# A change to a kernel

A Trainium2 kernel in raw Bass. Each change is traced through the code before it is run; then its result is given, and at the end why.

## The inputs

From the reference program:

~~~python
D_MODEL = 1024
BATCH = 1
SEQ = 256
DEPTH = 1
MEM_LEN = 256
HEAD_DIM = 64
LRU_WIDTH = D_MODEL // 2
LRU_BLOCKS = 8
LRU_BLOCK_W = LRU_WIDTH // LRU_BLOCKS
CONV_W = 4
LRU_C = 8.0
MOBA_HEADS = 4
MOBA_WIDTH = MOBA_HEADS * HEAD_DIM
MOBA_BLOCK = 256
MOBA_TOPK = 3
Q_CHUNK = 128
MEM_HEADS = 4
MEM_WIDTH = MEM_HEADS * HEAD_DIM
MIX_WIDTH = LRU_WIDTH + MOBA_WIDTH + MEM_WIDTH
IN_WIDTH = 2 * LRU_WIDTH + 3 * MOBA_WIDTH + MEM_WIDTH
D_FF = ((8 * D_MODEL // 3 + 127) // 128) * 128
NORM_EPS = 1e-6
DEPTH_2 = 2
CONV_DIM = 512
CONV_WIDTH = 3
NSA_HEADS = 8
NSA_GROUPS = 2
HEADS_PER_GROUP = NSA_HEADS // NSA_GROUPS
ROT_DIM = HEAD_DIM // 4
ROPE_THETA = 500000.0
CMP_BLOCK = 32
CMP_STRIDE = 16
CMP_HIDDEN = 256
SLC_BLOCK = 64
N_SELECT = 16
WINDOW = 512
MEM_HEAD_DIM = 128
D_FF_2 = 2816
Q_BLOCK = 128
EPS = 1e-6
NEG = -1e30
BIG = 1e30
MIX_IN = 3 * CONV_DIM + NSA_HEADS * HEAD_DIM + 6 * NSA_GROUPS * HEAD_DIM + 3 * NSA_HEADS + MEM_HEADS * MEM_HEAD_DIM + 3 * D_MODEL
def setup_inputs(seed=0):
    out = dict(first_inputs(seed))
    for name, value in second_inputs(seed + 1).items():
        if name != "x":
            out[name + "_2"] = value
    return out
def setup_inputs(seed=0):
    import zlib
    import numpy as np
    out = dict(_drawn_inputs(seed))
    spreads = {}
    factors = {'ffn1_norm': 3.093,
     'mix_norm': 3.153,
     'mem_norm': 8.0,
     'lru_a_b': 55.08,
     'lru_x_b': 46.236,
     'moba_q_norm': 8.0,
     'moba_k_norm': 8.0,
     'mem_q_norm': 8.0,
     'mem_k_norm': 8.0,
     'ffn2_norm': 10.843,
     'mem_norm_2': 39.869,
     'cmp_pos_k_2': 64.0,
     'cmp_k_b1_2': 200.0,
     'cmp_v_b1_2': 200.0,
     'lru_conv_b': 4.967,
     'ffn1_norm_pre_2': 38.467,
     'ffn1_norm_post_2': 55.275,
     'mix_norm_post_2': 30.786,
     'cmp_pos_v_2': 8.0,
     'cmp_k_w1_2': 8.0,
     'cmp_k_w2_2': 8.0,
     'cmp_v_w1_2': 8.0,
     'cmp_v_w2_2': 8.0,
     'w_branch_nsa_2': 6.361,
     'ffn2_norm_pre_2': 44.349,
     'ffn2_norm_post_2': 64.0,
     'conv_w_2': 4.635,
     'w_branch_conv_2': 4.719}
    for name, (base, spread) in spreads.items():
        noise = np.random.default_rng([zlib.crc32(name.encode()), seed]).standard_normal(out[name].shape)
        drawn = base * np.exp(spread * noise) if base else spread * noise
        out[name] = __import__('jax').numpy.asarray(drawn.astype(out[name].dtype))
    for name, factor in factors.items():
        out[name] = (out[name] * factor).astype(out[name].dtype)
    return out
~~~

## The kernel

This version passes the check below. Parts that the changes do not touch are left out, as marked.

~~~python
from contextlib import ExitStack
import numpy as np
import concourse.bass as bass
from concourse import mybir
F32 = mybir.dt.float32
F32R = mybir.dt.float32r
I32 = mybir.dt.int32
ALU = mybir.AluOpType
ACT = mybir.ActivationFunctionType
AX_X = mybir.AxisListType.X
P = 128
T = 256
TT = T // P
D = 1024
KD = D // P
# ... lines 16 to 22 left out
HD = 64
MEM_HD = 128
LRU_TILES = 4
# ... lines 26 to 28 left out
CMP_BLOCK, CMP_STRIDE = 32, 16
N_CMP = T // CMP_STRIDE - 1
CMP_HIDDEN = 256
CMP_PAIRS = CMP_BLOCK // 2
GROUPS = 2
NSA_HEADS = 8
GATES = 3 * NSA_HEADS
ROT = 8
ROPE_THETA = 500000.0
UNIT = 2048
# ... lines 39 to 44 left out
B1_LRU_X, B1_QK, B1_VC, B1_LRU_G, B1_OUT = B1_MEM + 2, B1_MEM + 4, B1_MEM + 6, B1_MEM + 8, B1_MEM + 10
# ... lines 46 to 50 left out
L_KV, L_Q, L_KVS, L_QMEM, L_STEPS = L_CONV + 6, L_CONV + 7, L_CONV + 9, L_CONV + 11, L_CONV + 13
L_MERGE = [L_STEPS + k for k in (0, 3, 6, 7)] + [L_STEPS + k for k in range(8, 16)]
L_CMP = (L_STEPS + 1, L_STEPS + 4)
# ... lines 54 to 61 left out
F1_LRU_G = (16, 17)
F1_HEADS = {"q": 12, "k": 13, "mem_k": 14, "mem_q": 15}
F_MEMK, F_MEMV, F_CONV, F_KV, F_GATE, F_Q, F_GATE_T, F_KVS, F_QMEM, F_PLAIN = 0, 2, 4, 10, 11, 12, 14, 15, (17, 20), 18
F_MERGE = [21, 24, 29, 32] + list(range(34, 42))
F_CMP, F_HID, F_ROT, F_KCVC, F_FILLS = (22, 27), (26, 31), (23, 25, 28, 30), 33, 42
assert F1_FILLS % 3 == 0 and F_FILLS % 3 == 0
# ... lines 68 to 86 stand in the diff
    at = 0
    for name, width in widths:
        table[name] = (at, width)
        at += width
    return at
B1P_N = columns(B1P, [("a_w", 512), ("x_w", 512), ("conv_w", 16), ("conv_b", 4), ("a_b", 4), ("x_b", 4),
                      ("lam", 4), ("g_mem", 8), ("g_heads", 4)])
LP_N = columns(LP, [("gate_w", KD * GATES), ("k_w2", 256), ("v_w2", 128), ("k_b1", 2), ("v_b1", 2),
                    ("pos_k", 16), ("pos_v", 16), ("conv_w", 12), ("g_mem", 8)])
CONST = {}
CONST_N = columns(CONST, [("ident", P), ("causal", 384), ("zero", 1), ("cmp_mask", TT * 16),
                          ("cmp_valid", TT), ("inv_freq", ROT)])
ALIBI_N = 4 * 384
class Section:
    def __init__(self, layer=None):
        self.layer = layer
    def at(self, first, per_layer, k):
        return k if self.layer is None else self.layer * per_layer + (first + k)
# ... lines 105 to 110 left out
    def fill(self, f):
        return self.at(F1_FILLS, F_FILLS, f)
def wait(eng, sem, value):
    if not isinstance(value, int) or value > 0:
        eng.wait_ge(sem, value)
class Steps:
    def __init__(self, eng, sem, first, per_layer):
        self.eng, self.sem, self.totals = eng, sem, (first, per_layer)
    def enter(self, sec):
        self.sec, self.n = sec, 0
# ... lines 121 to 131 left out
class Job:
    def __init__(self, q, k, v, bias, scale, keys, causal, m, row, tile, first, last, factor=None):
        self.q, self.k, self.v, self.bias, self.scale = q, k, v, bias, scale
        self.keys, self.causal, self.m, self.row = keys, causal, m, row
        self.tile, self.first, self.last, self.factor = tile, first, last, factor
        self.key_tiles = -(-keys // P)
        self.tile_done = last and (m == P or row > 0)
    def width(self, i):
        return min(self.keys, P * (i + 1)) if self.causal else self.keys
    def rows(self, kt):
        return min(P, self.keys - P * kt)
    def span(self, kt):
        return P * kt if self.causal else 0
    def blocks(self):
        return [(kt, i, T * kt + P * i - self.span(kt))
                for kt in range(self.key_tiles) for i in range(TT) if P * i >= self.span(kt)]
    def pt_width(self):
        return T * self.key_tiles - sum(self.span(kt) for kt in range(self.key_tiles))
def build(nc, stream, b1_params, l_params, pre_in, post_in, x_in, mem1_in, mem2_in, pos_in, const_in, alibi_in, out):
    with ExitStack() as ctx:
# ... lines 152 to 159 left out
        def new(name, shape, dtype=F32):
            return place(name, shape, room(4 * int(np.prod(shape[1:]))), dtype)
        raw = new("raw", [P, RING, UNIT])
        hi = new("hi", [P, RING, UNIT], F32R)
        lo = new("lo", [P, RING, UNIT], F32R)
        x = new("x", [P, TT, D])
        r_scaled = room(8192)
# ... lines 167 to 175 stand in the diff
        memkT = place("memkT", [P, 4, T], r_memk)
        lru_y = place("lru_y", [P, LRU_TILES, T], r_memk)
        memv = new("memv", [P, TT, 512])
        r_big = room(24576)
        mem_in = place("mem_in", [P, TT, D], r_big)
        memT_hi = place("memT_hi", [P, KD, T], r_big + 8192, F32R)
        memT_lo = place("memT_lo", [P, KD, T], r_big + 16384, F32R)
        lru_in = place("lru_in", [P, LRU_TILES, T + CONV_W - 1], r_big)
        lru_xb = place("lru_xb", [P, LRU_TILES, T], r_big + 4160)
        lru_r = place("lru_r", [P, LRU_TILES, T], r_big + 4160 + 4096)
        lru_i = place("lru_i", [P, LRU_TILES, T], r_big + 4160 + 2 * 4096)
        lru_m = place("lru_m", [P, LRU_TILES, T], r_big)
        lru_a = place("lru_a", [P, LRU_TILES, T], r_big + 4160 + 3 * 4096)
# ... lines 189 to 191 left out
        merge = place("merge", [P, 3 * KD * T], r_big)
# ... lines 193 to 209 left out
        qT = place("qT", [P, 4, T], r_qT)
# ... lines 211 to 214 left out
        headT = place("headT", [P, 8, T], r_headT)
# ... lines 216 to 219 left out
        v_sb = new("v_sb", [P, TT, 2, P])
        r_prob = room(4096)
        prob = place("prob", [P, 2, TT, T], r_prob)
# ... lines 223 to 228 left out
        probT = place("probT", [P, 2, 512], r_pT)
# ... lines 230 to 237 left out
        hid = [new(f"hid{c}", [P, 2, GROUPS * N_CMP]) for c in range(2)]
        kcT = new("kcT", [P, GROUPS * N_CMP])
        vc = new("vc", [P, GROUPS, HD])
        gates = new("gates", [P, TT, GATES])
# ... lines 242 to 251 left out
        lam_t = new("lam_t", [P, 7, LRU_TILES])
# ... lines 253 to 261 left out
        ident = cst("ident")
        causal = cst("causal")
        cmp_mask = cst("cmp_mask").rearrange("p (i n) -> p i n", i=TT)
        def psum(name):
            return ctx.enter_context(nc.psum_tensor(name, [P, 4, 512], F32))
        acc = psum("acc")
        work = psum("work")
        def sem(name):
            return ctx.enter_context(nc.semaphore(name))
        landed = [sem(f"landed{s}") for s in range(RING)]
        hi_ready, lo_ready, unit_used = sem("hi_ready"), sem("lo_ready"), sem("unit_used")
        ident_loaded, x_loaded, mem_loaded = sem("ident_loaded"), [sem(f"x_loaded{i}") for i in range(TT)], sem("mem_loaded")
        tables_loaded, half_set = sem("tables_loaded"), sem("half_set")
        sq_ready, pow_asked, pow_ready = sem("sq_ready"), sem("pow_asked"), sem("pow_ready")
        xs_ready, xT_ready = sem("xs_ready"), sem("xT_ready")
        xhi_ready, xlo_ready = sem("xhi_ready"), sem("xlo_ready")
        pre_loaded, post_loaded = sem("pre_loaded"), sem("post_loaded")
        silu_ready, h_ready = sem("silu_ready"), sem("h_ready")
        hThi_ready, hTlo_ready = sem("hThi_ready"), sem("hTlo_ready")
        sum0_ready, sum1_ready = sem("sum0_ready"), sem("sum1_ready")
        ysq_ready, x_ready = sem("ysq_ready"), sem("x_ready")
# ... lines 283 to 289 stand in the diff
                                                      sem("lam_ready"))
        xb_ready, lru_a_ready, m2_ready, mult_ready, lruy_ready, lruhi_ready = (
            sem("xb_ready"), sem("lru_a_ready"), sem("m2_ready"), sem("mult_ready"), sem("lruy_ready"),
            sem("lruhi_ready"))
        lrulo_ready, gelu_ready = sem("lrulo_ready"), sem("gelu_ready")
        gwhi_ready, gwlo_ready = sem("gwhi_ready"), sem("gwlo_ready")
        hi_piece = sem("hi_piece")
        conv_ready, convhi_ready, convlo_ready = sem("conv_ready"), sem("convhi_ready"), sem("convlo_ready")
        rot_ready, cmpx_ready, cmphi_ready, cmplo_ready = (sem("rot_ready"), sem("cmpx_ready"),
                                                           sem("cmphi_ready"), sem("cmplo_ready"))
        br_half, gate_ready = sem("br_half"), sem("gate_ready")
        br_read, merged_ready = sem("br_read"), sem("merged_ready")
        mhi_ready, mlo_ready = sem("mhi_ready"), sem("mlo_ready")
        stored = sem("stored")
# ... lines 304 to 311 stand in the diff
                    return headT[HD * (h % 2):HD * (h % 2) + HD, 2 * kind + h // 2, :]
                made = []
                for h in range(4):
                    made.append(Job(
                        q=lambda i, h=h: head(0, h)[:, P * i:P * i + P], k=lambda n, h=h: head(1, h)[:, 0:n],
                        v=lambda kt, h=h: v_sb[:, kt, h // 2, HD * (h % 2):HD * (h % 2) + HD],
                        bias=lambda i, n, h=h: alibi[:, h, P * i:P * i + n], scale=HD ** -0.5, keys=T,
                        causal=True, m=HD, row=HD * (h % 2), tile=h // 2, first=True, last=True))
                for h in range(4):
                    made.append(Job(
                        q=lambda i, h=h: head(2, h)[:, P * i:P * i + P], k=lambda n, h=h: head(3, h)[:, 0:n],
                        v=lambda kt, h=h: memv[:, kt, T + HD * h:T + HD * h + HD],
                        bias=lambda i, n: cst("zero").to_broadcast([P, n]), scale=HD ** -0.5, keys=T,
                        causal=False, m=HD, row=HD * (h % 2), tile=2 + h // 2, first=True, last=True))
                return made
            made = []
            for h in range(4):
                made.append(Job(
                    q=lambda i, h=h: qmemT[:, h, P * i:P * i + P], k=lambda n, h=h: memkT[:, h, 0:n],
# ... lines 331 to 357 stand in the diff
            b = 2 if t < 4 else 1
            return br_hi[b][:, t % 4, :], br_lo[b][:, t % 4, :]
# ... lines 360 to 383 left out
        def _(sp):
            def load(sec, n, at, trip=0, static=False):
                wait(sp, lo_ready, sec.unit(n - RING + 1) + trip * RING)
# ... lines 387 to 456 left out
        def _(act):
            def split_high(sec, n, trip=0):
                s = n % RING
                wait(act, unit_used, sec.unit(n - RING + 1) + trip * RING)
                act.wait_ge(landed[s], sec.landed(n) + trip * 16)
                nc.scalar.activation(hi[:, s, :], raw[:, s, :], ACT.Copy).then_inc(hi_ready, 1)
            def high_piece(sec, n, begin, end):
                s = n % RING
                if begin == 0:
                    act.wait_ge(unit_used, sec.unit(n - RING + 1))
                    act.wait_ge(landed[s], sec.landed(n))
                nc.scalar.activation(hi[:, s, begin:end], raw[:, s, begin:end], ACT.Copy).then_inc(hi_ready if end == UNIT else hi_piece, 1)
            def load_pre(sec, r):
                row = r if sec.layer is None else sec.layer * 3 + (3 + r)
# ... lines 471 to 485 left out
            def mem_high(sec, r, gain):
                act.wait_ge(xT_ready, sec.at(16, 16, 4 + r + 1))
                for c in range(2):
                    kt = 2 * r + c
                    ins = nc.scalar.activation(memT_hi[:, kt, :], work[:, 2 + r % 2, T * c:T * c + T], ACT.Copy,
                                               scale=gain[:, kt:kt + 1])
                ins.then_inc(xhi_ready, 1)
            def ffn(sec, u0, k, begin=None, mem_gain=None, more=True):
# ... lines 494 to 523 left out
                nc.scalar.activation(hT_last[0].rearrange("p f t -> p (f t)"), h_sb, ACT.Copy).then_inc(hThi_ready, 1)
# ... lines 525 to 542 left out
            def copy_out(bank, dst, func=ACT.Copy):
                nc.scalar.activation(dst, bank, func).then_inc(evac_done, 1)
            def pair(tile, w):
                return tile[:, 2 * w:2 * w + 2, :].rearrange("p c t -> p (c t)")
            def exps(sec, n, job):
                for i in range(TT):
                    act.wait_ge(scored, sec.at(2 * JOBS[0], 2 * JOBS[1], 2 * n + i + 1))
                    p = prob[:, n % 2, i, 0:job.width(i)]
                    nc.scalar.activation(p, p, ACT.Exp, bias=soft[:, n % 2, 0, i:i + 1], scale=-1.0,
# ... lines 552 to 562 stand in the diff
            load_pre(sec, 0)
            act.dma_start(const[:, P:CONST_N], const_in[:, P:CONST_N]).then_inc(tables_loaded, 16)
# ... lines 565 to 593 left out
            nc.scalar.activation(lam_t[:, 1, :], lam_t[:, 0, :], ACT.Exp).then_inc(lam_exp, 1)
            for w in range(2):
                bank = by_unit(sec, F1_LRU_X + w, B1_LRU_X + w)
                nc.scalar.activation(lru_in[:, 2 * w:2 * w + 2, CONV_W - 1:], bank.rearrange("p (c t) -> p c t", c=2),
                                     ACT.Copy).then_inc(evac_done, 1)
# ... lines 599 to 604 left out
            for i in range(TT):
                bank = by_unit(sec, F1_VC + i, B1_VC + 1)
                nc.scalar.activation(v_sb[:, i, :, :].rearrange("p s n -> p (s n)"), bank[:, 0:T], ACT.Copy)
                nc.scalar.activation(heads1[:, i, 8:12, :].rearrange("p h d -> p (h d)"), bank[:, T:2 * T],
                                     ACT.Copy).then_inc(evac_done, 1)
            for w in range(4):
                bank = by_small(sec, F1_GATE + w, S1_GATE + w)
                dst, bias = (lru_r, b1p("a_b")) if w < 2 else (lru_i, b1p("x_b"))
# ... lines 613 to 615 left out
                ins.then_inc(evac_done, 1)
            def head_out(name):
                kind = HEADS[name]
                nc.scalar.activation(pair(headT, kind), by_small(sec, F1_HEADS[name], S1_HEADS[name]), ACT.Copy,
                                     scale=b1p("g_heads")[:, kind:kind + 1]).then_inc(evac_done, 1)
            for name in ("q", "k", "mem_k"):
                head_out(name)
# ... lines 623 to 645 stand in the diff
            act.wait_ge(evac_done, F1_FILLS)
            nc.scalar.activation(lru_g, lru_g, ACT.Gelu_apprx_tanh).then_inc(gelu_ready, 1)
            split_high(sec, B1_OUT + 3)
            act.wait_ge(lruy_ready, 1)
            nc.scalar.activation(mix_hi[:, 0:LRU_TILES, :], lru_y, ACT.Copy).then_inc(lruhi_ready, 1)
            split_high(sec, B1_OUT + 4)
# ... lines 652 to 660 left out
            with act.Fori(0, LAYERS) as layer:
# ... lines 662 to 720 left out
                for c in range(2):
                    nc.scalar.activation(cmp_hi[c], cmp_x[c].rearrange("p m g n -> p m (g n)"), ACT.Copy).then_inc(cmphi_ready, 1)
# ... lines 723 to 731 left out
                def step_work(kind, k):
# ... lines 733 to 739 left out
                    elif kind == "hid":
# ... lines 741 to 744 left out
                        ins.then_inc(evac_done, 1)
                    elif kind == "rot":
                        copy_out(by_small(sec, F_ROT[k], S_ROT[k]), pair(headT, k))
                    else:
                        bank = by_small(sec, F_KCVC, S_KCVC)
                        nc.scalar.activation(kcT, bank[:, 0:GROUPS * N_CMP], ACT.Copy)
                        copy_out(bank[0:N_CMP, T:T + GROUPS * HD], vc[0:N_CMP, :, :].rearrange("p g d -> p (g d)"))
                def sigmoid(b):
                    g = merge[:, KD * T * b:KD * T * (b + 1)]
# ... lines 754 to 785 stand in the diff
                sigmoid(BRANCHES[2])
                for w in range(3, 6):
                    split_high(sec, L_BR + w + 2)
                for c in range(4):
                    act.wait_ge(merged_ready, layer * 4 + c + 1)
                    nc.scalar.activation(pair(merged_hi, c), pair(merged, c), ACT.Copy).then_inc(mhi_ready, 1)
# ... lines 792 to 803 left out
        def _(dve):
# ... lines 805 to 809 left out
            def low_piece(sec, n, begin, end, count):
                s = n % RING
                if end == UNIT:
                    dve.wait_ge(hi_ready, sec.unit(n + 1))
                else:
                    dve.wait_ge(hi_piece, sec.at(*PIECES, count))
                ins = nc.vector.tensor_tensor(lo[:, s, begin:end], raw[:, s, begin:end], hi[:, s, begin:end].bitcast(F32), ALU.subtract)
                if end == UNIT:
                    ins.then_inc(lo_ready, 1)
# ... lines 819 to 916 left out
            def score(sec, n, job):
                dve.wait_ge(qk_ready, sec.at(*JOBS, n + 1))
                nc.vector.memset(soft[:, n % 2, 2, :], 0.0)
# ... lines 920 to 926 stand in the diff
                dve.wait_ge(exp_ready, sec.at(2 * JOBS[0], 2 * JOBS[1], 2 * n + 2))
                step.link(nc.vector.reciprocal(soft[:, n % 2, 2, :], soft[:, n % 2, 1, :]))
                for i in range(TT):
                    p = prob[:, n % 2, i, 0:job.width(i)]
                    if job.factor is None:
                        ins = nc.vector.tensor_scalar(p, p, soft[:, n % 2, 2, i:i + 1], None, ALU.mult)
                    else:
                        ins = nc.vector.tensor_scalar(p, p, soft[:, n % 2, 2, i:i + 1], job.factor(i), ALU.mult, ALU.mult)
                    ins.then_inc(p_ready, 1)
            def low_tile(sec, job):
                if job.tile_done:
                    dve.wait_ge(tile_hi, sec.at(*TILES, job.tile + 1))
                    high, low = tile_dst(sec, job.tile)
                    nc.vector.tensor_tensor(low, tile_bank(job.tile), high.bitcast(F32), ALU.subtract).then_inc(tile_lo, 1)
# ... lines 941 to 949 left out
            def begin():
# ... lines 951 to 953 left out
                nc.vector.tensor_scalar(lam_t[:, 2, :], lam, -1.0, 0.0, ALU.mult, ALU.max).then_inc(lam_asked, 1)
                nc.vector.tensor_tensor(lam_t[:, 0, :], lam, lam_t[:, 6, :], ALU.min).then_inc(lam_asked, 1)
# ... lines 956 to 982 left out
            for half in range(2):
                split_low(sec, B1_LRU_X + half + 3)
                dve.wait_ge(evac_done, F1_LRU_X + half + 1)
# ... lines 986 to 1005 left out
            dve.wait_ge(evac_done, F1_QK + 2)
# ... lines 1007 to 1009 left out
            head_scaled(6, 0, 8)
            split_low(sec, B1_VC + 3)
# ... lines 1012 to 1030 stand in the diff
                    dve.wait_ge(lru_a_ready, c + 1)
                    step.link(nc.vector.tensor_tensor(lru_y[:, c, :], lru_a[:, c, :], lru_a[:, c, :], ALU.mult))
# ... lines 1033 to 1043 stand in the diff
            step.after(xi)
            step.link(nc.vector.tensor_tensor(lru_xb, lru_xb, lru_r, ALU.mult))
            for c in range(LRU_TILES):
                ins = nc.vector.tensor_tensor_scan(lru_m[:, c, :], lru_a[:, c, :], lru_xb[:, c, :], 0.0, ALU.mult, ALU.add)
            step.link(ins)
            dve.wait_ge(gelu_ready, 1)
            nc.vector.tensor_tensor(lru_y, lru_m, lru_g, ALU.mult).then_inc(lruy_ready, 1)
# ... lines 1051 to 1079 left out
            with dve.Fori(0, LAYERS) as layer:
# ... lines 1081 to 1136 left out
                dve.wait_ge(evac_done, sec.fill(F_GATE_T + 1))
# ... lines 1138 to 1156 left out
                def step_work(kind, k):
                    if kind == "merge":
                        split_low(sec, L_MERGE[k] + 2)
# ... lines 1160 to 1188 stand in the diff
                    dve.wait_ge(mhi_ready, layer * 4 + c + 1)
                    c2 = slice(2 * c, 2 * c + 2)
                    nc.vector.tensor_tensor(merged_lo[:, c2, :], merged[:, c2, :], merged_hi[:, c2, :].bitcast(F32),
                                            ALU.subtract).then_inc(mlo_ready, 1)
                for w in range(6):
# ... lines 1194 to 1200 stand in the diff
                    dve.wait_ge(gate_ready, layer * 3 + b + 1)
                    for k in range(2):
# ... lines 1203 to 1236 left out
        def _(pe):
# ... lines 1238 to 1253 left out
            def bank_free(sec, f, trip=0):
                wait(pe, evac_done, sec.fill(f - 2) + trip * 3)
# ... lines 1256 to 1262 left out
            def rows(sec, n, f, a=(xT_hi, xT_lo)):
                for half in range(2):
                    rows_unit(sec, n, f, half, a)
# ... lines 1266 to 1288 left out
            def channels(sec, n, f, trip=0, a=(xT_hi, xT_lo), begin=0, end=2 * KD):
                if begin == 0:
                    bank_free(sec, f, trip)
                    parts_ready(sec, n, trip)
                last = channel_steps(work[:, f % 3, :], n, a, begin, end)
                if end == 2 * KD:
                    last.then_inc(unit_used, 1)
# ... lines 1296 to 1378 left out
            def output(sec, n, a, ready, first=0):
# ... lines 1380 to 1385 left out
                for i in range(TT):
                    for c in range(2):
                        if i == 0 and c == 1:
                            parts_ready(sec, n + 3)
                        last = rows_half(n + 2 + c, 1 - first, i, acc[:, 2 * i + c, :], *a, first, ready if (c, i) == (0, 0) else None)
                        if (i, c) == (0, 1):
# ... lines 1392 to 1425 stand in the diff
            x_transposed(sec, 0)
            ffn(sec, B1_FFN1, 0, 0, mem=True)
# ... lines 1428 to 1445 left out
            def head_turn(name):
                kind = HEADS[name]
                transposes(sec, F1_HEADS[name], lambda c, i: heads1[:, i, 4 * kind + 2 * c:4 * kind + 2 * c + 2, :].rearrange("p h d -> p (h d)"))
            pe.wait_ge(heads_ready, 2)
            for name in ("q", "k", "mem_k"):
# ... lines 1451 to 1471 stand in the diff
                elif kt == KD - 1:
                    pe.wait_ge(tile_lo, jobs[-1].tile + 1)
                elif kt == 0:
                    pe.wait_ge(lrulo_ready, 1)
            output(sec, B1_OUT, (mix_hi, mix_lo), mixed_ready, first=1)
            x_transposed(sec, 3)
            ffn(sec, B1_FFN2, 1, F1_FILLS)
            with pe.Fori(0, LAYERS) as layer:
# ... lines 1480 to 1501 left out
                pe.wait_ge(evac_done, sec.fill(F_GATE + 1))
# ... lines 1503 to 1530 left out
                def compressed_out():
                    k_w2, v_w2 = (lp(name).rearrange("p (t d) -> p t d", t=2) for name in ("k_w2", "v_w2"))
                    pe.wait_ge(evac_done, sec.fill(F_HID[1] + 1))
# ... lines 1534 to 1543 left out
                def step_work(kind, k):
                    if kind == "merge":
                        channels(sec, L_MERGE[k], F_MERGE[k])
                    elif kind == "cmp":
                        compressed(k)
                    elif kind == "hid":
# ... lines 1550 to 1557 stand in the diff
                assert F_HID[0] - 2 > F_CMP[0] and F_ROT[3] + 1 >= F_HID[1] - 2 > F_CMP[1]
                operands = {0: F_QMEM[1] + 1, FIRST_NSA: F_ROT[3] + 1, FIRST_NSA + 2: F_KCVC + 1}
# ... lines 1560 to 1579 stand in the diff
                        pe.wait_ge(br_read, layer * 12 + (2 * w - 2))
                    parts_ready(sec, n)
# ... lines 1582 to 1587 left out
                            last.then_inc(br_half, 1)
                    last.then_inc(unit_used, 1)
# ... lines 1590 to 1596 stand in the diff
                pe.wait_ge(tile_lo, sec.at(*TILES, TILES[1]))
                branch(4)
# ... lines 1599 to 1629 left out
def ffn_units(w_in, w_out):
# ... lines 1631 to 1636 left out
    order = list(into[0])
# ... lines 1638 to 1640 left out
def output_units(w, first=0):
# ... lines 1642 to 1647 left out
    for name, value in fields.items():
        at, n = table[name]
# ... lines 1650 to 1656 left out
        at = 64 * (n % 2)
        t[at:at + 64, n // 2, at:at + 64] = w[n]
    return t
def constants():
    q = np.arange(P)
    made = np.zeros((P, CONST_N), np.float32)
    def put(name, value):
        at, n = CONST[name]
# ... lines 1665 to 1734 left out
~~~

## The check

Each version is built for the chip and then run in the instruction-level simulator with its race detector on. The run must end, and the outputs must be finite and agree with the reference within bounds. A version can fail by a data race, a semaphore race, a deadlock, NaN or inf, wrong values, a read of memory that it has not written, or a refusal by the build. The simulator fills memory that was never written with NaN and refuses most reads of bytes that still belong to an earlier tile.

## Change 1, to the kernel above

~~~diff
--- before.py
+++ after.py
@@ -68,19 +68,19 @@
 S1_GATE, S1_SMALL = 0, 8
 S1_HEADS = {"q": 4, "k": 5, "mem_k": 6, "mem_q": 7}
 S_GATE, S_GATE_T, S_PLAIN, S_ROT, S_HID, S_KCVC, S_SMALL = 0, 1, 2, (4, 5, 7, 8), (6, 9), 10, 11
-STEP_WORK = {0: (("cmp", 0),),
-             1: (("rot", 0), ("merge", 1), ("rot", 1), ("hid", 0)),
-             2: (("cmp", 1), ("rot", 2), ("merge", 2), ("rot", 3)),
-             3: (("hid", 1), ("merge", 3)),
-             4: (("kcvc", 0),)}
+STEP_WORK = {0: (("cmp", 0), ("rot", 0), ("merge", 1), ("rot", 1), ("hid", 0)),
+             1: (("cmp", 1), ("rot", 2), ("merge", 2), ("rot", 3), ("hid", 1), ("merge", 3)),
+             2: (("kcvc", 0),)}
 HEADS = {"q": 0, "k": 1, "mem_q": 2, "mem_k": 3}
-FIRST_NSA = 4
-CONV_STEP = 6
+FIRST_NSA = 2
+CONV_STEP = 3
 CONV_FREE = 8
-def merge_part(n):
-    h, b = divmod(n - FIRST_NSA, 3)
-    cuts = (0, 6, 11, 2 * KD)
-    return (4 + h, cuts[b], cuts[b + 1]) if n >= FIRST_NSA else None
+def merge_parts(p):
+    if p < FIRST_NSA:
+        return ()
+    t, b = divmod(p - FIRST_NSA, 3)
+    first = 4 + 2 * t
+    return (((first, 0, 11),), ((first, 11, 2 * KD), (first + 1, 0, 6)), ((first + 1, 6, 2 * KD),))[b]
 BRANCHES = (0, 2, 1)
 B1P, LP = {}, {}
 def columns(table, widths):
@@ -167,9 +167,9 @@
         xs = place("xs", [P, TT, D], r_scaled)
         heads1 = place("heads1", [P, TT, 16, HD], r_scaled)
         rot = place("rot", [P, TT, 16, HD], r_scaled)
+        params = new("params", [P, max(B1P_N, LP_N)])
         xT_hi = new("xT_hi", [P, KD, T], F32R)
         xT_lo = new("xT_lo", [P, KD, T], F32R)
-        params = new("params", [P, max(B1P_N, LP_N)])
         pre = new("pre", [P, D])
         post = new("post", [P, D])
         r_memk = room(4096)
@@ -283,7 +283,7 @@
         small_ready, evac_done = sem("small_ready"), sem("evac_done")
         qk_ready, scored, exp_ready, p_ready = sem("qk_ready"), sem("scored"), sem("exp_ready"), sem("p_ready")
         pT_ready, pT_copied = sem("pT_ready"), sem("pT_copied")
-        tile_ready, tile_hi, tile_lo = sem("tile_ready"), sem("tile_hi"), sem("tile_lo")
+        values_done, tile_hi, tile_lo = sem("values_done"), sem("tile_hi"), sem("tile_lo")
         trig_asked, trig_ready = sem("trig_asked"), sem("trig_ready")
         dve_step, pool_step = sem("dve_step"), sem("pool_step")
         heads_ready, lam_asked, lam_exp, lam_ready = (sem("heads_ready"), sem("lam_asked"), sem("lam_exp"),
@@ -304,8 +304,9 @@
         block = ctx.enter_context(nc.Block())
         POWS = (10, 13)
         JOBS = (8, 28)
+        PAIRS = (4, 14)
         TILES = (4, 8)
-        PIECES = (6, 2 * NSA_HEADS)
+        PIECES = (2, NSA_HEADS)
         def jobs_of(sec):
             if sec.layer is None:
                 def head(kind, h):
@@ -331,27 +332,34 @@
                     v=lambda kt, h=h: memv[:, kt, MEM_HD * h:MEM_HD * h + MEM_HD],
                     bias=lambda i, n: cst("zero").to_broadcast([P, n]), scale=MEM_HD ** -0.5, keys=T, causal=False,
                     m=MEM_HD, row=0, tile=h, first=True, last=True))
-            for h in range(NSA_HEADS):
+            def nsa(h, s):
                 g, pair, row = h // (NSA_HEADS // GROUPS), h // 2, HD * (h % 2)
                 rows = slice(row, row + HD)
                 common = dict(scale=HD ** -0.5, m=HD, row=row, tile=4 + pair)
-                for s in range(2):
-                    made.append(Job(
-                        q=lambda i, rows=rows, pair=pair: headT[rows, pair, P * i:P * i + P],
-                        k=lambda n, rows=rows, g=g, s=s: headT[rows, 4 + 2 * s + g, 0:n],
-                        v=lambda kt, g=g, s=s: v_sb[:, kt, s, HD * g:HD * g + HD],
+                if s < 2:
+                    return Job(
+                        q=lambda i: headT[rows, pair, P * i:P * i + P],
+                        k=lambda n: headT[rows, 4 + 2 * s + g, 0:n],
+                        v=lambda kt: v_sb[:, kt, s, HD * g:HD * g + HD],
                         bias=lambda i, n: causal[:, P * i:P * i + n], keys=T, causal=True,
                         first=s == 0, last=False,
-                        factor=lambda i, h=h, s=s: gates[:, i, 3 * h + 1 + s:3 * h + 2 + s], **common))
-                made.append(Job(
-                    q=lambda i, rows=rows, pair=pair: qT[rows, pair, P * i:P * i + P],
-                    k=lambda n, rows=rows, g=g: kcT[rows, N_CMP * g:N_CMP * g + n],
-                    v=lambda kt, g=g: vc[0:N_CMP, g, :], bias=lambda i, n: cmp_mask[:, i, 0:n], keys=N_CMP,
+                        factor=lambda i: gates[:, i, 3 * h + 1 + s:3 * h + 2 + s], **common)
+                return Job(
+                    q=lambda i: qT[rows, pair, P * i:P * i + P],
+                    k=lambda n: kcT[rows, N_CMP * g:N_CMP * g + n],
+                    v=lambda kt: vc[0:N_CMP, g, :], bias=lambda i, n: cmp_mask[:, i, 0:n], keys=N_CMP,
                     causal=False, first=False, last=True,
-                    factor=lambda i, h=h: gates[:, i, 3 * h:3 * h + 1], **common))
+                    factor=lambda i: gates[:, i, 3 * h:3 * h + 1], **common)
+            for t in range(NSA_HEADS // 2):
+                for s in range(3):
+                    made += [nsa(2 * t, s), nsa(2 * t + 1, s)]
             return made
+        def pair_of(p):
+            return (2 * p, 2 * p + 1)
+        def score_bank(n):
+            return work[:, 3, :] if n % 4 == 3 else acc[:, n % 4, :]
         def tile_bank(t):
-            return (acc, work)[t % 2][:, 3, 0:T]
+            return acc[:, 3, T * (t % 2):T * (t % 2) + T]
         def tile_dst(sec, t):
             if sec.layer is None:
                 return mix_hi[:, 4 + t, :], mix_lo[:, 4 + t, :]
@@ -552,11 +560,12 @@
                                          accum_out=soft[:, n % 2, 1, i:i + 1]).then_inc(exp_ready, 1)
             def copy_pT(sec, n, job):
                 act.wait_ge(pT_ready, sec.at(*JOBS, n + 1))
+                wait(act, values_done, sec.at(*PAIRS, n // 2))
                 r, w = job.rows(0), job.pt_width()
-                nc.scalar.activation(probT[0:r, n % 2, 0:w], acc[0:r, 2, 0:w], ACT.Copy).then_inc(pT_copied, 1)
-            def high_tile(sec, job):
+                nc.scalar.activation(probT[0:r, n % 2, 0:w], score_bank(n)[0:r, 0:w], ACT.Copy).then_inc(pT_copied, 1)
+            def high_tile(sec, n, job):
                 if job.tile_done:
-                    act.wait_ge(tile_ready, sec.at(*TILES, job.tile + 1))
+                    act.wait_ge(values_done, sec.at(*PAIRS, n // 2 + 1))
                     nc.scalar.activation(tile_dst(sec, job.tile)[0], tile_bank(job.tile), ACT.Copy).then_inc(tile_hi, 1)
             sec = Section()
             act.dma_start(ident, const_in[:, 0:P]).then_inc(ident_loaded, 16)
@@ -623,23 +632,26 @@
             act.wait_ge(lam_ready, 1)
             act.wait_ge(evac_done, F1_GATE + 2)
             jobs = jobs_of(sec)
-            exps(sec, 0, jobs[0])
-            for n, job in enumerate(jobs):
-                if n + 1 < len(jobs):
-                    exps(sec, n + 1, jobs[n + 1])
-                if n == 0:
+            for p in range(len(jobs) // 2):
+                for n in pair_of(p):
+                    exps(sec, n, jobs[n])
+                if p == 0:
                     head_out("mem_q")
-                if n < LRU_TILES:
-                    nc.scalar.activation(lru_a[:, n, :], lru_r[:, n, :], ACT.Exp, scale=lam_t[:, 5, n:n + 1])
-                    nc.scalar.activation(lru_m[:, n, :], lru_r[:, n, :], ACT.Tanh, scale=lam_t[:, 6, n:n + 1]).then_inc(lru_a_ready, 1)
-                g, q = divmod(n, 4)
-                if q == 3:
+                if p < LRU_TILES // 2:
+                    for c in (2 * p, 2 * p + 1):
+                        nc.scalar.activation(lru_a[:, c, :], lru_r[:, c, :], ACT.Exp, scale=lam_t[:, 5, c:c + 1])
+                        nc.scalar.activation(lru_m[:, c, :], lru_r[:, c, :], ACT.Tanh, scale=lam_t[:, 6, c:c + 1]).then_inc(lru_a_ready, 1)
+                g, q = divmod(p, 2)
+                if q == 1:
                     copy_out(by_unit(sec, F1_LRU_G[g], B1_LRU_G + g), pair(lru_g, g))
-                copy_pT(sec, n, job)
-                high_piece(sec, B1_OUT + g, UNIT // 4 * q, UNIT // 4 * (q + 1))
-                if n:
-                    high_tile(sec, jobs[n - 1])
-            high_tile(sec, jobs[-1])
+                for n in pair_of(p):
+                    copy_pT(sec, n, jobs[n])
+                high_piece(sec, B1_OUT + g, UNIT // 2 * q, UNIT // 2 * (q + 1))
+                if p:
+                    for n in pair_of(p - 1):
+                        high_tile(sec, n, jobs[n])
+            for n in pair_of(p):
+                high_tile(sec, n, jobs[n])
             split_high(sec, B1_OUT + 2)
             act.wait_ge(m2_ready, 1)
             nc.scalar.activation(lru_r, lru_m, ACT.Sqrt).then_inc(mult_ready, 1)
@@ -754,32 +766,31 @@
                     nc.scalar.activation(g, g, ACT.Sigmoid).then_inc(gate_ready, 1)
                 jobs = jobs_of(sec)
                 step_work("merge", 0)
-                exps(sec, 0, jobs[0])
-                for n, job in enumerate(jobs):
-                    if n + 1 < len(jobs):
-                        exps(sec, n + 1, jobs[n + 1])
-                    for kind, k in STEP_WORK.get(n, ()):
+                for p in range(len(jobs) // 2):
+                    for n in pair_of(p):
+                        exps(sec, n, jobs[n])
+                    for kind, k in STEP_WORK.get(p, ()):
                         step_work(kind, k)
-                    if merge_part(n):
-                        w, begin, end = merge_part(n)
+                        if (p, kind, k) == (0, "hid", 0):
+                            split_high(sec, L_CMP[1] + 2)
+                    for w, begin, end in merge_parts(p):
                         if end == 2 * KD:
                             if w == CONV_FREE:
                                 act.wait_ge(convlo_ready, layer + 1)
                             merge_out(w)
-                    if n == CONV_STEP:
+                        high_piece(sec, L_MERGE[w] + 2, P * begin, P * end)
+                    if p == CONV_STEP:
                         nc.scalar.activation(br_hi[0], conv_y, ACT.Copy).then_inc(convhi_ready, 1)
-                    copy_pT(sec, n, job)
-                    if merge_part(n):
-                        w, begin, end = merge_part(n)
-                        high_piece(sec, L_MERGE[w] + 2, P * begin, P * end)
-                    if n:
-                        high_tile(sec, jobs[n - 1])
-                    if n == 1:
-                        split_high(sec, L_CMP[1] + 2)
+                    for n in pair_of(p):
+                        copy_pT(sec, n, jobs[n])
+                    if p:
+                        for n in pair_of(p - 1):
+                            high_tile(sec, n, jobs[n])
                 act.wait_ge(evac_done, sec.fill(F_FILLS))
                 sigmoid(BRANCHES[0])
                 split_high(sec, L_BR + 2)
-                high_tile(sec, jobs[-1])
+                for n in pair_of(p):
+                    high_tile(sec, n, jobs[n])
                 split_high(sec, L_BR + 3)
                 sigmoid(BRANCHES[1])
                 split_high(sec, L_BR + 4)
@@ -920,7 +931,7 @@
                 for i in range(TT):
                     w = job.width(i)
                     nc.vector.tensor_tensor_reduce(
-                        out=prob[:, n % 2, i, 0:w], in0=acc[:, n % 2, T * i:T * i + w], in1=job.bias(i, w),
+                        out=prob[:, n % 2, i, 0:w], in0=score_bank(n)[:, T * i:T * i + w], in1=job.bias(i, w),
                         scale=-job.scale, scalar=BIG, op0=ALU.add, op1=ALU.min,
                         accum_out=soft[:, n % 2, 0, i:i + 1]).then_inc(scored, 1)
             def normalise(sec, n, job):
@@ -1012,19 +1023,17 @@
             dve.wait_ge(evac_done, F1_VC + 2)
             head_roots(8, 4)
             head_scaled(7, 8, 4)
-            def out_low(n):
-                u, q = divmod(n, 4)
-                low_piece(sec, B1_OUT + u, UNIT // 4 * q, UNIT // 4 * (q + 1), 3 * u + q + 1)
+            def out_low(p):
+                u, q = divmod(p, 2)
+                low_piece(sec, B1_OUT + u, UNIT // 2 * q, UNIT // 2 * (q + 1), u + 1)
             jobs = jobs_of(sec)
             dve.wait_ge(tables_loaded, 48)
-            score(sec, 0, jobs[0])
-            normalise(sec, 0, jobs[0])
-            for n, job in enumerate(jobs):
-                if n + 1 < len(jobs):
-                    score(sec, n + 1, jobs[n + 1])
-                    normalise(sec, n + 1, jobs[n + 1])
-                if 1 <= n <= LRU_TILES:
-                    c = n - 1
+            for p in range(len(jobs) // 2):
+                for n in pair_of(p):
+                    score(sec, n, jobs[n])
+                for n in pair_of(p):
+                    normalise(sec, n, jobs[n])
+                for c in (2 * p, 2 * p + 1) if p < LRU_TILES // 2 else ():
                     if c == 0:
                         dve.wait_ge(evac_done, F1_GATE + 4)
                     xi = step.mark(nc.vector.tensor_tensor(lru_xb[:, c, :], lru_xb[:, c, :], lru_i[:, c, :], ALU.mult))
@@ -1033,11 +1042,14 @@
                     ins = nc.vector.scalar_tensor_tensor(lru_m[:, c, :], lru_y[:, c, :], 1.0, lru_m[:, c, :], ALU.add, ALU.mult)
                     if c == LRU_TILES - 1:
                         ins.then_inc(m2_ready, 1)
-                if n:
-                    out_low(n - 1)
-                    low_tile(sec, jobs[n - 1])
-            out_low(len(jobs) - 1)
-            low_tile(sec, jobs[-1])
+                if p > 1:
+                    for n in pair_of(p - 2):
+                        low_tile(sec, jobs[n])
+                if p:
+                    out_low(p - 1)
+            out_low(p)
+            for n in pair_of(p - 1) + pair_of(p):
+                low_tile(sec, jobs[n])
             split_low(sec, B1_OUT + 2)
             dve.wait_ge(mult_ready, 1)
             step.link(nc.vector.memset(lru_r[:, :, 0:1], 1.0))
@@ -1160,29 +1172,27 @@
                     elif kind == "cmp":
                         for half in range(2):
                             split_low(sec, L_CMP[k] + half + 2)
-                def merge_low(n):
-                    w, begin, end = merge_part(n)
-                    h, b = divmod(n - FIRST_NSA, 3)
-                    low_piece(sec, L_MERGE[w] + 2, P * begin, P * end, 2 * h + b + 1)
+                def merge_low(p):
+                    for w, begin, end in merge_parts(p):
+                        low_piece(sec, L_MERGE[w] + 2, P * begin, P * end, w - 4 + 1)
                 jobs = jobs_of(sec)
                 step_work("merge", 0)
-                score(sec, 0, jobs[0])
-                normalise(sec, 0, jobs[0])
-                for n, job in enumerate(jobs):
-                    if n + 1 < len(jobs):
-                        score(sec, n + 1, jobs[n + 1])
-                    for kind, k in STEP_WORK.get(n, ()):
+                for p in range(len(jobs) // 2):
+                    for n in pair_of(p):
+                        score(sec, n, jobs[n])
+                    for n in pair_of(p):
+                        normalise(sec, n, jobs[n])
+                    if p > 1:
+                        for n in pair_of(p - 2):
+                            low_tile(sec, jobs[n])
+                    for kind, k in STEP_WORK.get(p, ()):
                         step_work(kind, k)
-                    if merge_part(n - 1):
-                        merge_low(n - 1)
-                    if n == CONV_STEP + 1:
+                    merge_low(p)
+                    if p == CONV_STEP + 1:
                         dve.wait_ge(convhi_ready, layer + 1)
                         nc.vector.tensor_tensor(br_lo[0], conv_y, br_hi[0].bitcast(F32), ALU.subtract).then_inc(convlo_ready, 1)
-                    if n + 1 < len(jobs):
-                        normalise(sec, n + 1, jobs[n + 1])
-                    if n:
-                        low_tile(sec, jobs[n - 1])
-                merge_low(len(jobs) - 1)
+                for n in pair_of(p - 1):
+                    low_tile(sec, jobs[n])
                 partial = []
                 gate = merge.rearrange("p (b c t) -> p b c t", b=3, c=KD)
                 def merged_low(c):
@@ -1194,7 +1204,8 @@
                     split_low(sec, L_BR + w + 2)
                     b, half = w // 2, w % 2
                     if w == 1:
-                        low_tile(sec, jobs[-1])
+                        for n in pair_of(p):
+                            low_tile(sec, jobs[n])
                     if w == 5:
                         merged_low(0)
                         merged_low(1)
@@ -1392,34 +1403,41 @@
                             last.then_inc(sum0_ready, 1)
                         elif i == 1:
                             last.then_inc(unit_used, 1)
-            def scores(sec, n, job):
-                if n >= 2:
-                    pe.wait_ge(scored, sec.at(2 * JOBS[0], 2 * JOBS[1], 2 * n - 2))
-                for i in range(TT):
-                    w = job.width(i)
-                    last = nc.tensor.matmul(acc[:, n % 2, T * i:T * i + w], job.q(i), job.k(w), start=True, stop=True)
-                last.then_inc(qk_ready, 1)
-            def turn(sec, n, job):
-                pe.wait_ge(p_ready, sec.at(2 * JOBS[0], 2 * JOBS[1], 2 * n + 2))
-                if n >= 1:
-                    pe.wait_ge(pT_copied, sec.at(*JOBS, n))
-                for kt, i, at in job.blocks():
-                    r = job.rows(kt)
-                    last = nc.tensor.transpose(acc[0:r, 2, at:at + P], prob[:, n % 2, i, P * kt:P * kt + r], ident)
-                last.then_inc(pT_ready, 1)
-            def values(sec, n, job):
-                pe.wait_ge(pT_copied, sec.at(*JOBS, n + 1))
-                if job.first and job.tile >= 2:
-                    pe.wait_ge(tile_lo, sec.at(*TILES, job.tile - 1))
-                at = 0
-                for kt in range(job.key_tiles):
-                    r, span = job.rows(kt), job.span(kt)
-                    y = tile_bank(job.tile)[job.row:job.row + job.m, span:T]
-                    last = nc.tensor.matmul(y, job.v(kt), probT[0:r, n % 2, at:at + T - span],
-                                            start=job.first and kt == 0, stop=job.last and kt == job.key_tiles - 1)
-                    at += T - span
-                if job.tile_done:
-                    last.then_inc(tile_ready, 1)
+            def scores(sec, p, jobs):
+                a, b = pair_of(p)
+                if p >= 2:
+                    pe.wait_ge(pT_copied, sec.at(*JOBS, b - 3))
+                for i in range(TT):
+                    for n in (a, b):
+                        job = jobs[n]
+                        w = job.width(i)
+                        last = nc.tensor.matmul(score_bank(n)[:, T * i:T * i + w], job.q(i), job.k(w), start=True, stop=True)
+                        if i == TT - 1:
+                            last.then_inc(qk_ready, 1)
+            def turn(sec, p, jobs):
+                for n in pair_of(p):
+                    job = jobs[n]
+                    pe.wait_ge(p_ready, sec.at(2 * JOBS[0], 2 * JOBS[1], 2 * n + 2))
+                    for kt, i, at in job.blocks():
+                        r = job.rows(kt)
+                        last = nc.tensor.transpose(score_bank(n)[0:r, at:at + P], prob[:, n % 2, i, P * kt:P * kt + r], ident)
+                    last.then_inc(pT_ready, 1)
+            def value(job, n, kt):
+                r, span = job.rows(kt), job.span(kt)
+                at = sum(T - job.span(k) for k in range(kt))
+                y = tile_bank(job.tile)[job.row:job.row + job.m, span:T]
+                return nc.tensor.matmul(y, job.v(kt), probT[0:r, n % 2, at:at + T - span],
+                                        start=job.first and kt == 0, stop=job.last and kt == job.key_tiles - 1)
+            def values(sec, p, jobs):
+                a, b = pair_of(p)
+                pe.wait_ge(pT_copied, sec.at(*JOBS, b + 1))
+                if jobs[a].first and jobs[a].tile:
+                    pe.wait_ge(tile_lo, sec.at(*TILES, jobs[a].tile))
+                tiles = range(jobs[a].key_tiles)
+                order = [(n, kt) for n in (a, b) for kt in tiles] if jobs[a].m == P else [(n, kt) for kt in tiles for n in (a, b)]
+                for n, kt in order:
+                    last = value(jobs[n], n, kt)
+                last.then_inc(values_done, 1)
             sec = Section()
             pe.sem_inc(unit_used, 1)
             pe.wait_ge(ident_loaded, 16)
@@ -1451,21 +1469,21 @@
                 head_turn(name)
             jobs = jobs_of(sec)
             pe.wait_ge(evac_done, F1_HEADS["k"] + 1)
-            scores(sec, 0, jobs[0])
-            for n, job in enumerate(jobs):
-                if n + 1 < len(jobs):
-                    if n + 1 == 4:
-                        pe.wait_ge(evac_done, F1_HEADS["mem_q"] + 1)
-                    scores(sec, n + 1, jobs[n + 1])
-                if n == 0:
+            scores(sec, 0, jobs)
+            for p in range(len(jobs) // 2):
+                if p == 0:
                     pe.wait_ge(heads_ready, 3)
                     head_turn("mem_q")
-                g, q = divmod(n, 4)
-                channels(sec, B1_LRU_G + g, F1_LRU_G[g], begin=4 * q, end=4 * q + 4)
-                turn(sec, n, job)
-                if n:
-                    values(sec, n - 1, jobs[n - 1])
-            values(sec, len(jobs) - 1, jobs[-1])
+                g, q = divmod(p, 2)
+                channels(sec, B1_LRU_G + g, F1_LRU_G[g], begin=8 * q, end=8 * q + 8)
+                turn(sec, p, jobs)
+                if p:
+                    values(sec, p - 1, jobs)
+                if p + 1 < len(jobs) // 2:
+                    if p + 1 == 2:
+                        pe.wait_ge(evac_done, F1_HEADS["mem_q"] + 1)
+                    scores(sec, p + 1, jobs)
+            values(sec, p, jobs)
             def mixed_ready(kt):
                 if kt == LRU_TILES:
                     pe.wait_ge(tile_lo, jobs[-1].tile)
@@ -1550,8 +1568,8 @@
                         hidden(k)
                     elif kind == "rot":
                         pe.wait_ge(rot_ready, layer + 1)
-                        if k == 1:
-                            bank_free(sec, F_HID[0])
+                        if k % 2:
+                            bank_free(sec, F_HID[k // 2])
                         transposes(sec, F_ROT[k], lambda c, i: rot[:, i, 4 * k + 2 * c:4 * k + 2 * c + 2, :].rearrange("p h d -> p (h d)"))
                     else:
                         compressed_out()
@@ -1560,20 +1578,19 @@
                 jobs = jobs_of(sec)
                 step_work("merge", 0)
                 pe.wait_ge(evac_done, sec.fill(operands[0]))
-                scores(sec, 0, jobs[0])
-                for n, job in enumerate(jobs):
-                    if n + 1 < len(jobs):
-                        if n + 1 in operands:
-                            pe.wait_ge(evac_done, sec.fill(operands[n + 1]))
-                        scores(sec, n + 1, jobs[n + 1])
-                    for kind, k in STEP_WORK.get(n, ()):
+                scores(sec, 0, jobs)
+                for p in range(len(jobs) // 2):
+                    for kind, k in STEP_WORK.get(p, ()):
                         step_work(kind, k)
-                    if merge_part(n):
-                        w, begin, end = merge_part(n)
+                    for w, begin, end in merge_parts(p):
                         channels(sec, L_MERGE[w], F_MERGE[w], begin=begin, end=end)
-                    turn(sec, n, job)
-                    if n:
-                        values(sec, n - 1, jobs[n - 1])
+                    turn(sec, p, jobs)
+                    if p:
+                        values(sec, p - 1, jobs)
+                    if p + 1 < len(jobs) // 2:
+                        if p + 1 in operands:
+                            pe.wait_ge(evac_done, sec.fill(operands[p + 1]))
+                        scores(sec, p + 1, jobs)
                 def branch(w):
                     b, n = BRANCHES[w // 2], L_BR + w
                     if w >= 2:
@@ -1590,7 +1607,7 @@
                 pe.wait_ge(convlo_ready, layer + 1)
                 pe.wait_ge(evac_done, sec.fill(F_FILLS))
                 branch(0)
-                values(sec, len(jobs) - 1, jobs[-1])
+                values(sec, p, jobs)
                 branch(1)
                 branch(2)
                 branch(3)
~~~

### Trace

1. Hunks in order:
 - `STEP_WORK`, `FIRST_NSA`, `CONV_STEP` and `merge_parts` are re-keyed from jobs to pairs.
 - `params` moves ahead of `xT_hi`/`xT_lo`.
 - `tile_ready` becomes `values_done`; `PAIRS` (4, 14) is new; `PIECES` becomes (2, 8).
 - NSA jobs are ordered by head pair. `score_bank` is acc 0, 1, 2 and work 3. `tile_bank` is one half of acc bank 3.
 - ACT: `copy_pT`, `high_tile` and both job loops. DVE: `score`, both loops, `low_tile` two pairs late. PE: `scores`, `turn`, `values`, both loops, `bank_free` on odd `rot`.

2. Does a score bank get overwritten too soon? Pair p uses acc 0,1 for even p and acc 2, work 3 for odd p. `scores` waits `pT_copied` >= b-3. For p=2, b=5 gives 2, so jobs 0 and 1 are copied. For p=13, b=27 gives 24, so jobs 22 and 23 of pair 11 are copied. `turn` writes the bank the scores came from, after `p_ready` 2n+2, which follows DVE's read. Closed by those two waits. Heads on rows 0 and 64 form different row tiles, but `scores` sends a and b to different banks.

3. Is `prob[:, n % 2]` still being transposed when DVE writes the next pair? `score` waits `qk_ready` n+1, and PE issues `scores(p+1)` after `turn(p)`. The Trainium skill's TensorE page says matmuls start and complete in program order, so the signal covers the transposes. `probT[:, n % 2]` is rewritten after `wait(act, values_done, ... n // 2)`: job 2 needs 1, job 26 needs 13. Both are closed.

4. Can accumulation in acc bank 3 lose partial sums? The skill's PSUM page says a start clears bits over the whole bank in the written quadrants. For m=64 the two heads occupy partitions 0-63 and 64-127, different quadrants, so interleaving is safe. For m=128, `order` finishes both kt of a before b starts. NSA tile 4 spans pairs 2, 3, 4; tile 5 first starts at pair 5. No two open groups share a quadrant.

5. Bank 3 readers against PE: `values` waits `tile_lo` >= `jobs[a].tile`. Layer pair 1 (tiles 2,3) waits 2; pair 2 (tile 4) waits 4; pair 5 waits 5; pair 11 (tile 7) waits 7. Every earlier reader has finished.

6. Layer pairs 0 and 1 each complete two tiles. May DVE read tile 0 while ACT reads tile 1 in bank 3? `tile_hi` >= 1 alone would allow it. However, DVE reaches `low_tile` of pair 0 at p=2 after `normalise` of jobs 4 and 5, which waits on their `exp_ready`. ACT issues those exps after both `high_tile` calls at p=1. ACT's queue is strict FIFO, and the completion signals of the later exps follow both reads. Pair 1 at p=3 has the same shape.

7. Deadlock in the first block: PE p=2 runs `values(1)`, needing `tile_lo` 1. DVE gives it at p=2 after `normalise` of jobs 4,5; PE issued their scores at the end of p=1, and ACT runs their exps before `copy_pT`. At the end, DVE's `out_low(3)` needs ACT's piece after `copy_pT` 6,7, hence `values_done` 3, from PE p=3, which needs `tile_lo` 2 from DVE p=3. Then tile 2 is lowered, `values(3)` gets its 3, and tile 3 follows. No cycle.

8. Deadlock in a layer, p=3: PE `values(2)` needs `tile_lo` 4. DVE lowers pair 1 at p=3 before `merge_low(3)`; ACT raised it at the end of p=2. ACT's copies wait `values_done` 3, given by that PE call. At p=6, tile 4 is lowered before `values(5)` needs 5. No cycle.

9. Step units: merge 0 splits unit 2, cmp 0 splits 3,4, merge 1 splits 5, the special ACT line after hid 0 splits 6, cmp 1 leads to 7, merge 2 to 8, merge 3 to 9. DVE's low splits are 5, then 6,7, then 8, 9. Unit 6 follows PE's merge 1, which is issued before hid 0. Fill order 22 through 33 matches `F_CMP`, `F_ROT`, `F_MERGE`, `F_HID`, `F_KCVC`.

10. The old NSA operand wait stood before hid 1 and freed its bank. Now `rot` 3 calls `bank_free(sec, F_HID[1])`, waiting 29 fills: fill 28, the previous user of bank 31 % 3 = 1, is evacuated, and so is cmp fill 27. `operands` at 2 needs 31, after p=1; at 4 needs 34, after kcvc at p=2. Pair 4 is the first compressed pair. Closed.

11. Pieces: each w from 4 to 11 has one non-final piece, eight in all, matching `PIECES`; `w - 4 + 1` counts 1 to 8. At p=3 the order is (4, 11..16), then (5, 0..6), on ACT, DVE and PE alike. The last is p=13, (11, 6..16), giving unit L_STEPS+17. In the first block `u + 1` counts 1, 2. Unit 11's first piece at p=3 waits for PE's end of unit 8, issued before the next channel part.

12. LRU work: p=0 handles c 0,1 and p=1 handles 2,3, with `lru_a_ready` up to 4; the number of `step.link` calls is unchanged. Convolution at p=3 and 4 precedes the `CONV_FREE` evacuation at p=9.

13. Do the tail's `branch` writes meet tile 7, now in acc 3? The bank lines of `branch` are left out. If branch(1) used acc 3, its write would be unordered with `high_tile`/`low_tile`. The printed `evac_done` wait for all fills before `branch(0)` is the guard that work banks need, and `br_read` 2w-2 indicates two alternating sets. That fits work and acc low banks, away from acc 3, without proving it. In the first block, `output` reaches acc 3 after `mixed_ready` has waited for tile 3's low part.

14. The move of `params` shifts addresses without growth. The printed `place` calls over `r_scaled` fit its 8192 bytes; left-out placements cannot be judged. The early rot 2 and 3 evacuations at p=1 follow all four memory scores on PE.

15. The riskiest new access is the shared acc bank 3, closed by `tile_lo` for PE and by the later `exp_ready` wait for ACT against DVE. No printed line gives a fault; the hidden branch banks leave a residual risk of a race. The forecast is a pass.

Verdict before the run: it passes the check (chance of passing: 76 in 100).

### Result

The version passed the check. It also gave the right result on a Trainium2 chip.

## Why change 1 passed

A near version failed with a data race:

~~~text
PsumBankConflict: PSUM bank conflict (core 0): PE WRITE(work) and the earlier Activation READ(work) both use PSUM bank 5, partitions 0-31, and nothing orders them: the earlier instruction is Activation instruction #405 and engine PE is only synchronized with Activation instructions through #404.
Prior Instruction I-1337 : ACT Activation wait:S[small_ready]>=R[Activation_tmp_1334] out=[dt.float32@headT_100_set+1024:[[2048, 128], [1, 512]]] in=[dt.float32@work_set+512:[[2048, 128], [1, 512]], 0, 1, 0] func=ActivationFunctionType.Copy  update:S[evac_done]++1
[cut]
~~~

From that version to this one:

~~~diff
--- before.py
+++ after.py
@@ -1569,6 +1569,6 @@
                     elif kind == "rot":
                         pe.wait_ge(rot_ready, layer + 1)
-                        if k == 1:
-                            bank_free(sec, F_HID[0])
+                        if k % 2:
+                            bank_free(sec, F_HID[k // 2])
                         transposes(sec, F_ROT[k], lambda c, i: rot[:, i, 4 * k + 2 * c:4 * k + 2 * c + 2, :].rearrange("p h d -> p (h d)"))
                     else:
~~~

The easiest place to break is `hidden(1)`. The shorter `STEP_WORK` puts ("hid", 1) in pair step 1, ahead of the wait `operands[FIRST_NSA]` = `F_ROT[3] + 1` = 31. In the earlier kernel that wait ran at n = 3, before the same item, and protected the bank.

Fill `F_HID[1]` = 31 uses work bank 31 % 3 = 1, last used by `F_ROT[2]` = 28. Now `if k % 2: bank_free(sec, F_HID[k // 2])` waits at rot 3 for `sec.fill(29)`, which includes the evacuation of fill 28. The rule comes from the code: a fill needs the evacuation of the fill three earlier.

The near version had `if k == 1: bank_free(sec, F_HID[0])`, so nothing there waited for fill 28. Its message names the ACT reader: output `headT` +1024 is rot pair 2, and input `work` +512 is work bank 1, PSUM bank 5. The PE instruction is not named; it is likely the write of `hidden(1)`. PE being synchronized through #404 but not #405 fits a wait that stops at fill 27. The Trainium skill's PSUM page says such a bank × quadrant overlap raises `PSUM_COLLISION`; the near version on a chip is not run.

The trace in hindsight. Step 10 decided it: it names the lost operand wait, the 29-fill wait, fill 28 and bank 31 % 3 = 1, and all four recount correctly. 

Step 15 ranks acc bank 3 as the riskiest access, while the near run broke in a work bank that step 10 had already closed. Step 13 rested on left-out bank lines and a guess; the pass settles that doubt for the simulator run. Step 11 used the ring depth, which is not printed, and step 14 left other placements unjudged.

To carry over. When work items move earlier relative to the waits in a loop over rotating PSUM banks, find for each moved fill the wait that covers the bank's previous evacuation. Check every instance of a guarded kind, here both `F_HID` fills.
